# A change to a kernel

A Trainium2 kernel in Tile. Each change is traced through the code before it is run; then its result is given, and at the end why.

## The inputs

From the reference program:

~~~python
D_MODEL = 2048
BATCH = 1
SEQ = 512
DEPTH = 1
CHUNK = 64
FOX_HEADS = 8
FOX_HEAD_DIM = 128
FOX_WIDTH = FOX_HEADS * FOX_HEAD_DIM
Q_BLOCK = 128
FORGET_BIAS_INIT = 3.0
POOL_WINDOWS = (2, 4, 8, 16)
POOL_GROUPS = len(POOL_WINDOWS)
POOL_WIDTH = 1024
POOL_GROUP_DIM = POOL_WIDTH // POOL_GROUPS
N_BRANCHES = 2
IN_SPLITS = (
    FOX_WIDTH,
    2 * FOX_WIDTH,
    3 * FOX_WIDTH,
    3 * FOX_WIDTH + FOX_HEADS,
    3 * FOX_WIDTH + FOX_HEADS + POOL_WIDTH,
)
IN_COLS = 3 * FOX_WIDTH + FOX_HEADS + POOL_WIDTH + N_BRANCHES * D_MODEL
PEER_HEADS = 8
PEER_KEYS = 128
PEER_EXPERTS = PEER_KEYS * PEER_KEYS
PEER_QUERY_DIM = 256
PEER_HALF = PEER_QUERY_DIM // 2
PEER_TOPK = 16
PEER_TOKEN_BLOCK = 128
RMS_EPS = 1e-6
kernel_name = "hybrid_fox_pool_peer_block"
_drawn_inputs = setup_inputs
def setup_inputs(seed: int = 0) -> dict:
    key = jax.random.key(seed)
    ks = jax.random.split(key, 20)
    f32 = jnp.float32
    def nrm(k, shape, std):
        return jax.random.normal(k, shape, f32) * std
    return {
        "x": nrm(ks[0], (BATCH, SEQ, D_MODEL), 1.0),
        "norm1_g": 1.0 + nrm(ks[1], (DEPTH, D_MODEL), 0.02),
        "w_in": nrm(ks[2], (DEPTH, D_MODEL, IN_COLS), D_MODEL ** -0.5),
        "forget_bias": FORGET_BIAS_INIT + nrm(ks[3], (DEPTH, FOX_HEADS), 0.5),
        "q_norm_g": 1.0 + nrm(ks[4], (DEPTH, FOX_HEAD_DIM), 0.02),
        "k_norm_g": 1.0 + nrm(ks[5], (DEPTH, FOX_HEAD_DIM), 0.02),
        "pool_group_w": nrm(ks[6], (DEPTH, POOL_GROUPS, POOL_GROUP_DIM, POOL_GROUP_DIM),
                            POOL_GROUP_DIM ** -0.5),
        "pool_scale": 1.0 + nrm(ks[7], (DEPTH, POOL_WIDTH), 0.02),
        "w_branch_attn": nrm(ks[8], (DEPTH, FOX_WIDTH, D_MODEL), FOX_WIDTH ** -0.5),
        "w_branch_pool": nrm(ks[9], (DEPTH, POOL_WIDTH, D_MODEL), POOL_WIDTH ** -0.5),
        "w_out": nrm(ks[10], (DEPTH, D_MODEL, D_MODEL), D_MODEL ** -0.5),
        "norm2_g": 1.0 + nrm(ks[11], (DEPTH, D_MODEL), 0.02),
        "peer_w_query": nrm(ks[12], (DEPTH, D_MODEL, PEER_HEADS * PEER_QUERY_DIM), D_MODEL ** -0.5),
        "peer_sub_keys_1": nrm(ks[13], (DEPTH, PEER_HEADS, PEER_KEYS, PEER_HALF), PEER_HALF ** -0.5),
        "peer_sub_keys_2": nrm(ks[14], (DEPTH, PEER_HEADS, PEER_KEYS, PEER_HALF), PEER_HALF ** -0.5),
        "peer_expert_u": nrm(ks[15], (DEPTH, PEER_EXPERTS, D_MODEL), D_MODEL ** -0.5),
        "peer_expert_v": nrm(ks[16], (DEPTH, PEER_EXPERTS, D_MODEL), PEER_HEADS ** -0.5),
    }
def setup_inputs(seed=0):
    import zlib
    import numpy as np
    out = dict(_drawn_inputs(seed))
    spreads = {}
    factors = {'norm1_g': 2.707,
     'q_norm_g': 6.212,
     'k_norm_g': 5.889,
     'pool_scale': 9.072,
     'norm2_g': 8.0}
    for name, (base, spread) in spreads.items():
        noise = np.random.default_rng([zlib.crc32(name.encode()), seed]).standard_normal(out[name].shape)
        drawn = base * np.exp(spread * noise) if base else spread * noise
        out[name] = __import__('jax').numpy.asarray(drawn.astype(out[name].dtype))
    for name, factor in factors.items():
        out[name] = (out[name] * factor).astype(out[name].dtype)
    return out
~~~

## The kernel

This version passes the check below.

~~~python
import math
from contextlib import ExitStack
import numpy as np
import concourse.bacc as _bacc
import concourse.bass as bass
import concourse.tile as tile
from concourse import mybir
from concourse.bass_utils import run_bass_kernel_spmd
from concourse._compat import with_exitstack
F32 = mybir.dt.float32
F32R = mybir.dt.float32r
I32 = mybir.dt.int32
U32 = mybir.dt.uint32
BF16 = mybir.dt.bfloat16
AF = mybir.ActivationFunctionType
OP = mybir.AluOpType
AX = mybir.AxisListType
P = 128
S = 512
D = 2048
KD = D // P
H = 8
TK = 16
HK = H * TK
NTB = S // P
ND = 384
NDB = ND // P
TC = 32
NC = ND // TC
IG = 4
NIG = P // IG
LAG = 10
EPS = 1e-6
NEG = -3.0e38
WINDOWS = (2, 4, 8, 16)
LEAD = 8
@with_exitstack
def block_kernel(ctx, tc, a):
    nc = tc.nc
    ctx.enter_context(tc.manual_schedule())
    const = ctx.enter_context(tc.tile_pool(name="const", bufs=1))
    wraw = ctx.enter_context(tc.tile_pool(name="wraw", bufs=3))
    wsp = ctx.enter_context(tc.tile_pool(name="wsp", bufs=2))
    psm = ctx.enter_context(tc.tile_pool(name="psm", bufs=4, space=bass.MemoryType.PSUM))
    psx = ctx.enter_context(tc.tile_pool(name="psx", bufs=4, space=bass.MemoryType.PSUM))
    dram = ctx.enter_context(tc.tile_pool(name="dram", bufs=1, space=bass.MemoryType.DRAM))
    def lpool(name):
        es = ExitStack()
        return es, es.enter_context(tc.tile_pool(name=name, bufs=1, side="left", reuse_waits="tile"))
    def rpool(name):
        es = ExitStack()
        return es, es.enter_context(tc.tile_pool(name=name, bufs=1, side="right", reuse_waits="tile"))
    z_d = dram.tile([2 * KD, P, S], F32, name="z_d")
    ap_d = dram.tile([4, P, 4, S], F32, name="ap_d")
    x2_d = dram.tile([4, P, 4, S], F32, name="x2_d")
    x2t_d = dram.tile([P, D], F32, name="x2t_d")
    a_d = dram.tile([LAG, P, IG, ND], F32, name="a_d")
    g_d = dram.tile([NC, P, P, TC], F32, name="g_d")
    vsrc = a["v"].rearrange("(p e) d -> p e d", p=P)
    plan = []
    def flat(ap):
        return ap.rearrange("p j t -> p (j t)")
    order1 = [("g", 0), ("g", 1), ("pin", 0), ("pin", 1), ("pg", 0)] + [("pin", i) for i in range(2, 8)]
    gi = 2
    for h in range(H):
        order1 += [("q", h), ("k", h), ("v", h)] + [("g", gi + i) for i in range(3)]
        gi += 3
    order1 += [("g", i) for i in range(gi, 2 * KD)]
    src1 = dict(g="wgl", pin="wpin", q="wq", k="wk", v="wv")
    for kind, i in order1:
        plan.append((a["wpg"] if kind == "pg" else a[src1[kind]][i],
                     None if kind == "pg" else "dve" if len(plan) < 1 else "pool"))
    for i in range(KD):
        plan.append((a["wbr"][i], "pool" if i > 1 else "dve"))
        if i == 0:
            for c in (2, 3, 0):
                plan.append((flat(ap_d[c]), None))
    for i in range(KD):
        plan.append((a["wo"][i], "pool"))
    for i in range(KD):
        plan.append((a["wqu"][i], "pool"))
    seq = [("u", g) for g in range(LAG)]
    for g in range(LAG, NIG):
        seq += [("u", g), ("v", g)]
        if g - LAG < LAG:
            seq.append(("v", g - LAG))
    for n, (kind, g) in enumerate(seq):
        for i in range(4):
            eng = "pool" if i % 2 == 0 or n < LAG else "dve"
            if kind == "u":
                plan.append((a["uT"][g * IG + i], eng))
            else:
                plan.append((vsrc[:, g * IG:(g + 1) * IG, i * 512:(i + 1) * 512], eng))
    st = dict(load=0, split=0, use=0)
    raws, parts = {}, {}
    def ensure_load(n):
        while st["load"] <= min(n, len(plan) - 1):
            i = st["load"]
            raw = wraw.tile([P, D], F32, name="wraw")
            src = plan[i][0]
            if len(src.shape) == 3:
                nc.sync.dma_start(raw.rearrange("p (i d) -> p i d", i=IG), src)
            else:
                nc.sync.dma_start(raw, src)
            raws[i] = raw
            st["load"] += 1
    def ensure_split(n):
        while st["split"] <= min(n, len(plan) - 1):
            i = st["split"]
            st["split"] += 1
            eng = plan[i][1]
            if eng is None:
                n += 1
                continue
            ensure_load(i)
            raw = raws.pop(i)
            hi = wsp.tile([P, D], F32R, name="whi")
            nc.scalar.copy(hi, raw)
            lo = wsp.tile([P, D], F32R, name="wlo")
            (nc.gpsimd if eng == "pool" else nc.vector).tensor_tensor(
                lo, raw, hi.bitcast(F32), op=OP.subtract)
            parts[i] = (hi, lo)
    def next_w(ahead=1):
        n = st["use"]
        st["use"] += 1
        ensure_split(n)
        if ahead:
            ensure_load(n + 2)
            ensure_split(n + ahead)
        return parts.pop(n)
    def next_raw():
        n = st["use"]
        st["use"] += 1
        ensure_load(n)
        st["split"] = max(st["split"], n + 1)
        return raws.pop(n).rearrange("p (j t) -> p j t", j=4)
    gens = []
    def run_gens():
        for g in list(gens):
            try:
                next(g)
            except StopIteration:
                gens.remove(g)
    def mm3(ps, terms, first=True, last=True):
        n = len(terms)
        for i, (wh, wl, xh, xl) in enumerate(terms):
            nc.tensor.matmul(ps, lhsT=wh, rhs=xh, start=first and i == 0, stop=False)
            nc.tensor.matmul(ps, lhsT=wh, rhs=xl, start=False, stop=False)
            nc.tensor.matmul(ps, lhsT=wl, rhs=xh, start=False, stop=last and i == n - 1)
    def wterms(hi, lo, xh, xl, k0=0, n=KD, m=P):
        return [(hi[:, (k0 + k) * m:(k0 + k + 1) * m], lo[:, (k0 + k) * m:(k0 + k + 1) * m],
                 xh[:, k, :], xl[:, k, :]) for k in range(n)]
    def split(pool, src, shape, tag, **kw):
        hi = pool.tile(shape, F32R, name=tag + "h", **kw)
        nc.scalar.copy(hi, src)
        lo = pool.tile(shape, F32R, name=tag + "l", **kw)
        nc.vector.tensor_tensor(lo, src, hi.bitcast(F32), op=OP.subtract)
        return hi, lo
    def bank():
        return psx.tile([P, S], F32, name="psx")
    def acc_bank():
        return psm.tile([P, S], F32, name="psm")
    g1 = const.tile([P, KD], F32, name="g1")
    nc.scalar.dma_start(g1, a["g1"])
    es_h, ph = lpool("ph")
    hh = ph.tile([P, KD, S], F32R, name="hh")
    hl = ph.tile([P, KD, S], F32R, name="hl")
    es_0, p0 = rpool("p0")
    xr = []
    for c in range(4):
        t = p0.tile([P, 4, S], F32, name="x%d" % c)
        nc.sync.dma_start(t.rearrange("p j t -> p (j t)"), a["xT"][c])
        xr.append(t)
        if c == 0:
            ensure_load(0)
    ensure_load(2)
    for c in range(4):
        for j in range(4):
            k = 4 * c + j
            nc.scalar.activation(hh[:, k, :], xr[c][:, j, :], AF.Copy, scale=g1[:, k:k + 1])
            nc.vector.scalar_tensor_tensor(hl[:, k, :], xr[c][:, j, :], g1[:, k:k + 1],
                                           hh[:, k, :].bitcast(F32), op0=OP.mult, op1=OP.subtract)
        if c == 0:
            ensure_split(0)
    ensure_split(1)
    first_z = [acc_bank()]
    hi, lo = next_w(0)
    mm3(first_z[0], wterms(hi, lo, hh, hl))
    ensure_load(2)
    jp = p0.tile([P, P], I32, name="jp")
    nc.gpsimd.iota(jp, pattern=[[1, P]], base=0, channel_multiplier=-1)
    iot = const.tile([P, P], F32, name="iot")
    nc.gpsimd.iota(iot, pattern=[[1, P]], base=0, channel_multiplier=0,
                   allow_small_or_imprecise_dtypes=True)
    ident = const.tile([P, P], F32, name="ident")
    nc.vector.tensor_scalar(ident, jp, 0.0, None, op0=OP.is_equal)
    ones = const.tile([P, P], F32, name="ones")
    nc.vector.memset(ones, 1.0)
    epsc = const.tile([P, 1], F32, name="epsc")
    nc.vector.memset(epsc, EPS)
    rcnt = const.tile([P, 16], F32, name="rcnt")
    nc.vector.tensor_scalar(rcnt, iot[:, :16], 1.0, None, op0=OP.add)
    nc.vector.reciprocal(rcnt, rcnt)
    g2 = const.tile([P, KD], F32, name="g2")
    nc.scalar.dma_start(g2, a["g2"])
    psc = const.tile([P, 8], F32, name="psc")
    nc.scalar.dma_start(psc, a["psc"])
    qg = const.tile([P, 1], F32, name="qg")
    nc.scalar.dma_start(qg, a["qg"])
    nc.vector.tensor_scalar(qg, qg, float(np.float32(P ** -0.5)), None, op0=OP.mult)
    kg = const.tile([P, 1], F32, name="kg")
    nc.scalar.dma_start(kg, a["kg"])
    fb = const.tile([H, 1], F32, name="fb")
    nc.scalar.dma_start(fb, a["fb"])
    ssqx = const.tile([P, S + NTB], F32, name="ssq")
    ssq = ssqx[:, :S]
    sqs = []
    for c in range(4):
        t = p0.tile([P, 4, S], F32, name="s%d" % c, bufs=1) if c < 2 else xr[c]
        nc.scalar.activation(t, xr[c], AF.Square)
        sqs.append(t)
        if c == 1:
            nc.vector.tensor_tensor(sqs[0], sqs[0], sqs[1], op=OP.add)
    hi, lo = next_w()
    nc.vector.tensor_tensor(sqs[2], sqs[2], sqs[3], op=OP.add)
    nc.vector.tensor_tensor(sqs[0], sqs[0], sqs[2], op=OP.add)
    nc.vector.tensor_tensor(sqs[0][:, 0:2], sqs[0][:, 0:2], sqs[0][:, 2:4], op=OP.add)
    nc.vector.tensor_tensor(ssq, sqs[0][:, 0], sqs[0][:, 1], op=OP.add)
    es_0.close()
    first_z.append(acc_bank())
    mm3(first_z[1], wterms(hi, lo, hh, hl))
    es_1, p1 = rpool("p1")
    rstd = p1.tile([P, S], F32, name="rstd")
    jq = p1.tile([P, P], I32, name="jq")
    nc.gpsimd.iota(jq, pattern=[[1, P]], base=0, channel_multiplier=-1)
    mask = p1.tile([P, P], F32, name="mask")
    nc.vector.tensor_scalar(mask, jq, 0.0, 1.0e30, op0=OP.is_gt, op1=OP.mult)
    def rsqrt_of(out, tmp, ms, dst=None):
        nc.scalar.activation(out, ms, AF.Ln, bias=epsc[:, 0:1], scale=1.0)
        nc.scalar.activation(out, out, AF.Exp, scale=-0.5)
        nc.vector.tensor_tensor(tmp, out, out, op=OP.mult)
        nc.vector.scalar_tensor_tensor(tmp, ms, epsc[:, 0:1], tmp, op0=OP.add, op1=OP.mult)
        nc.vector.tensor_scalar(tmp, tmp, -0.5, 1.5, op0=OP.mult, op1=OP.add)
        nc.vector.tensor_tensor(out if dst is None else dst, out, tmp, op=OP.mult)
    def mean_bcast(sq, n, ms):
        ps = bank()
        nc.tensor.matmul(ps, lhsT=ones, rhs=sq, start=True, stop=True)
        nc.scalar.activation(ms, ps, AF.Copy, scale=1.0 / n)
    def input_norm():
        mean_bcast(ssq, D, ssq)
        t = p1.tile([P, S], F32, name="sc", bufs=4)
        rsqrt_of(rstd, t, ssq)
    def scaled(ps, tag, bufs):
        t = p1.tile([P, S], F32, name=tag, bufs=bufs)
        nc.vector.tensor_tensor(t, ps, rstd, op=OP.mult)
        return t
    def gate(i, ps):
        z = scaled(ps, "zg", 2)
        if i == 2 * KD - 1:
            nc.sync.dma_start(z_d[i], z)
        else:
            gens.append(gate_out(i, z))
    def gate_out(i, z):
        nc.sync.dma_start(z_d[i], z)
        yield
    mixes = {}
    def pool_in(i, ps):
        g, kc = divmod(i, 2)
        w = WINDOWS[g]
        raw = scaled(ps, "qkv", 3)
        cur, step = raw, 1
        while step < w:
            nxt = p1.tile([P, S], F32, name="sc", bufs=4)
            nc.scalar.copy(nxt[:, :step], cur[:, :step])
            nc.vector.tensor_tensor(nxt[:, step:], cur[:, step:], cur[:, :S - step], op=OP.add)
            cur, step = nxt, 2 * step
        m = p1.tile([P, S], F32, name="sc", bufs=4)
        nc.vector.scalar_tensor_tensor(m[:, w:], cur[:, w:], 1.0 / w, raw[:, w:],
                                       op0=OP.mult, op1=OP.subtract)
        nc.vector.tensor_tensor(m[:, :w], cur[:, :w], rcnt[:, :w], op=OP.mult)
        nc.vector.tensor_tensor(m[:, :w], m[:, :w], raw[:, :w], op=OP.subtract)
        mixes[i] = split(p1, m, [P, S], "n%d" % kc, bufs=2)
        if kc == 1:
            gens.append(pool_group(g))
    def pool_group(g):
        yield
        for dt in range(2):
            ps = bank()
            terms = []
            for kc in range(2):
                o = (2 * g + kc) * 256 + dt * P
                terms.append((pgh[:, o:o + P], pgl[:, o:o + P]) + mixes[2 * g + kc])
            mm3(ps, terms)
            ob = p1.tile([P, S], F32, name="ob", bufs=2)
            i = 2 * g + dt
            nc.scalar.activation(ob, ps, AF.Copy, scale=psc[:, i:i + 1])
            nc.scalar.dma_start(ap_d[2 + i // 4, :, i % 4, :], ob)
    input_norm()
    for i in range(2):
        gate(i, first_z[i])
    cT = p1.tile([P, NTB, H], F32, name="cT")
    cc = p1.tile([H, S], F32, name="cc")
    fraw = p1.tile([P, KD * H], F32, name="fraw")
    nc.gpsimd.dma_start(fraw, a["wfl"])
    fhi, flo = split(p1, fraw, [P, KD * H], "fw")
    def forget(ps):
        z = p1.tile([H, S], F32, name="sc", bufs=4)
        nc.vector.tensor_tensor(z, ps[:H], rstd[:H], op=OP.mult)
        nc.vector.tensor_scalar(z, z, fb[:, 0:1], None, op0=OP.add)
        e = p1.tile([H, S], F32, name="sc", bufs=4)
        nc.scalar.activation(e, z, AF.Abs)
        nc.scalar.activation(e, e, AF.Exp, scale=-1.0)
        u = p1.tile([H, S], F32, name="sc", bufs=4)
        nc.vector.tensor_scalar(u, e, 1.0, None, op0=OP.add)
        l = p1.tile([H, S], F32, name="sc", bufs=4)
        nc.scalar.activation(l, u, AF.Ln)
        nc.vector.tensor_scalar(u, u, -1.0, None, op0=OP.add)
        nc.vector.tensor_tensor(e, e, u, op=OP.subtract)
        nc.vector.tensor_tensor(l, l, e, op=OP.add)
        nc.vector.scalar_tensor_tensor(z, z, 0.0, l, op0=OP.min, op1=OP.subtract)
        nc.vector.memset(u, 1.0)
        nc.vector.tensor_tensor_scan(cc, u, z, 0.0, op0=OP.mult, op1=OP.add)
        gens.append(forget_t())
    def forget_t():
        yield
        pt = bank()
        for b in range(NTB):
            nc.tensor.transpose(pt[:, b * H:(b + 1) * H], cc[:, b * P:(b + 1) * P], ident[:H, :H])
        nc.scalar.copy(cT, pt[:, :NTB * H].rearrange("p (b h) -> p b h", h=H))
    OFF = [0, 512, 896, 1152]
    SOFF = [0, 128, 384, 768]
    qk = {}
    def qk_in(h, ps, which):
        raw = scaled(ps, "qkv", 3)
        sq = p1.tile([P, S], F32, name="sq", bufs=2)
        nc.scalar.activation(sq, raw, AF.Square)
        gens.append(qk_norm(h, raw, sq, which))
    def qk_norm(h, raw, sq, which):
        yield
        ms = p1.tile([P, S], F32, name="ms")
        mean_bcast(sq, P, ms)
        r = p1.tile([P, S], F32, name="sc", bufs=4)
        t = p1.tile([P, S], F32, name="sc", bufs=4)
        rsqrt_of(r, t, ms)
        nc.vector.scalar_tensor_tensor(t, raw, (kg if which else qg)[:, 0:1], r,
                                       op0=OP.mult, op1=OP.mult)
        qk[h, which] = split(p1, t, [P, S], "n%d" % which, bufs=2)
    def attend(h, v):
        yield
        pv = bank()
        for b in range(NTB):
            nc.tensor.transpose(pv[:, b * P:(b + 1) * P], v[:, b * P:(b + 1) * P], ident)
        vh, vl = split(p1, pv, [P, S], "v")
        pc = bank()
        nc.tensor.matmul(pc, lhsT=ident[:H, h:h + 1].to_broadcast([H, P]), rhs=cc,
                         start=True, stop=True)
        ck = p1.tile([P, S], F32, name="ck")
        nc.scalar.copy(ck, pc)
        yield
        qh, ql = qk.pop((h, 0))
        kh, kl = qk.pop((h, 1))
        pr = p1.tile([P, 1280], F32, name="pr")
        sm = p1.tile([P, NTB, 2], F32, name="sm", bufs=2)
        for b in range(NTB):
            n = (b + 1) * P
            pss = bank()
            mm3(pss[:, :n], [(qh[:, b * P:n], ql[:, b * P:n], kh[:, :n], kl[:, :n])])
            ng = pr[:, SOFF[b]:SOFF[b] + n]
            nc.vector.scalar_tensor_tensor(ng, ck[:, :n], cT[:, b, h:h + 1], pss[:, :n],
                                           op0=OP.subtract, op1=OP.subtract)
            nc.vector.tensor_tensor(ng[:, b * P:n], ng[:, b * P:n], mask, op=OP.add)
            nc.vector.tensor_reduce(sm[:, b, 0:1], ng, axis=AX.X, op=OP.min)
            nc.scalar.activation(ng, ng, AF.Exp, bias=sm[:, b, 0:1], scale=-1.0,
                                 accum_out=sm[:, b, 1:2])
        for b in range(NTB):
            n = (b + 1) * P
            ng = pr[:, SOFF[b]:SOFF[b] + n]
            nc.vector.reciprocal(sm[:, b, 1:2], sm[:, b, 1:2])
            nc.vector.tensor_scalar(ng, ng, sm[:, b, 1:2], None, op0=OP.mult)
        yield
        PH = p1.tile([P, 1280], F32R, name="PH")
        PL = p1.tile([P, 1280], F32R, name="PL")
        for kb in range(NTB):
            pt = bank()
            n = S - kb * P
            for b in range(kb, NTB):
                o = SOFF[b] + kb * P
                nc.tensor.transpose(pt[:, (b - kb) * P:(b - kb + 1) * P], pr[:, o:o + P], ident)
            o = OFF[kb]
            nc.scalar.copy(PH[:, o:o + n], pt[:, :n])
            nc.vector.tensor_tensor(PL[:, o:o + n], pt[:, :n], PH[:, o:o + n].bitcast(F32),
                                    op=OP.subtract)
        yield
        pa = bank()
        for kb in range(NTB):
            o, n = OFF[kb], S - kb * P
            mm3(pa[:, kb * P:], [(vh[:, kb * P:(kb + 1) * P], vl[:, kb * P:(kb + 1) * P],
                                  PH[:, o:o + n], PL[:, o:o + n])],
                first=kb == 0, last=kb == NTB - 1)
        ob = p1.tile([P, S], F32, name="ob", bufs=2)
        nc.scalar.copy(ob, pa)
        nc.scalar.dma_start(ap_d[h // 4, :, h % 4, :], ob)
    for n, (kind, i) in enumerate(order1):
        if n < 2:
            continue
        if kind == "pg":
            raw = next_raw().rearrange("p j t -> p (j t)")
            pgh = p1.tile([P, D], F32R, name="PH")
            nc.scalar.copy(pgh, raw)
            pgl = p1.tile([P, D], F32R, name="PL")
            nc.gpsimd.tensor_tensor(pgl, raw, pgh.bitcast(F32), op=OP.subtract)
            continue
        hi, lo = next_w()
        run_gens()
        if n == len(order1) - 1:
            ensure_load(st["use"] + 3)
        ps = acc_bank()
        mm3(ps, wterms(hi, lo, hh, hl))
        if kind == "g":
            gate(i, ps)
        elif kind == "pin":
            pool_in(i, ps)
            if i == 7:
                run_gens()
                ps = acc_bank()
                mm3(ps[:H], wterms(fhi, flo, hh, hl, m=H))
                forget(ps)
        elif kind == "v":
            gens.append(attend(i, scaled(ps, "qkv", 3)))
        else:
            qk_in(i, ps, 0 if kind == "q" else 1)
    run_gens()
    assert not gens
    es_1.close()
    es_h.close()
    es_m, pm = rpool("pm")
    es_ap, pap = lpool("pap")
    es_2, p2 = lpool("p2")
    mh = pm.tile([P, KD, S], F32R, name="mh")
    ml = pm.tile([P, KD, S], F32R, name="ml")
    aph = pap.tile([P, KD, S], F32R, name="aph")
    apl = pap.tile([P, KD, S], F32R, name="apl")
    def gates_in(cb):
        ga = p2.tile([P, S], F32, name="ga", bufs=2)
        nc.sync.dma_start(ga, z_d[cb])
        gb = p2.tile([P, S], F32, name="gb", bufs=2)
        nc.sync.dma_start(gb, z_d[KD + cb])
        return ga, gb
    apr = p2.tile([P, 4, S], F32, name="apr")
    nc.sync.dma_start(apr, ap_d[1])
    wb0 = next_w(0)
    for c in (2, 3, 0, 1):
        rv = next_raw() if c != 1 else apr
        for j in range(4):
            k = 4 * c + j
            nc.scalar.copy(aph[:, k, :], rv[:, j, :])
            nc.vector.tensor_tensor(apl[:, k, :], rv[:, j, :], aph[:, k, :].bitcast(F32),
                                    op=OP.subtract)
        ensure_load(st["use"] + 2)
    gn = gates_in(0)
    for cb in range(KD):
        hi, lo = next_w() if cb else wb0
        if cb == 0:
            ensure_split(st["use"])
        ga, gb = gn
        nc.scalar.activation(ga, ga, AF.Sigmoid)
        nc.scalar.activation(gb, gb, AF.Sigmoid)
        if cb + 1 < KD:
            gn = gates_in(cb + 1)
        pb = acc_bank()
        mm3(pb, wterms(hi, lo, aph[:, 8:], apl[:, 8:], k0=8, n=8))
        pa = acc_bank()
        mm3(pa, wterms(hi, lo, aph, apl, k0=0, n=8))
        nc.vector.tensor_tensor(gb, gb, pb, op=OP.mult)
        nc.vector.tensor_tensor(ga, ga, pa, op=OP.mult)
        nc.vector.tensor_tensor(ga, ga, gb, op=OP.add)
        nc.scalar.copy(mh[:, cb, :], ga)
        nc.vector.tensor_tensor(ml[:, cb, :], ga, mh[:, cb, :].bitcast(F32), op=OP.subtract)
    es_2.close()
    es_ap.close()
    es_x, px = lpool("px")
    es_3, p3 = lpool("p3")
    nh = px.tile([P, KD, S], F32R, name="nh")
    nl = px.tile([P, KD, S], F32R, name="nl")
    ssq2 = ssqx
    def x_in(dt):
        t = p3.tile([P, S], F32, name="xr", bufs=4)
        nc.sync.dma_start(t, a["xT"][dt // 4].rearrange("p (j t) -> p j t", j=4)[:, dt % 4, :])
        return t
    tb = [None]
    def token_major(dt, xr):
        yield
        if dt % 4 == 0:
            tb[0] = bank()
        nc.tensor.transpose(tb[0][:, dt % 4 * P:(dt % 4 + 1) * P], xr[:, ND:], ident)
        if dt % 4 == 3:
            t = p3.tile([P, S], F32, name="xt")
            nc.scalar.copy(t, tb[0])
            nc.scalar.dma_start(x2t_d[:, (dt - 3) * P:(dt + 1) * P], t)
    xn = x_in(0)
    for dt in range(KD):
        hi, lo = next_w()
        run_gens()
        xr = xn
        if dt + 1 < KD:
            xn = x_in(dt + 1)
        ps = acc_bank()
        mm3(ps, wterms(hi, lo, mh, ml))
        nc.vector.tensor_tensor(xr, xr, ps, op=OP.add)
        nc.scalar.activation(nh[:, dt, :], xr, AF.Copy, scale=g2[:, dt:dt + 1])
        nc.vector.scalar_tensor_tensor(nl[:, dt, :], xr, g2[:, dt:dt + 1],
                                       nh[:, dt, :].bitcast(F32), op0=OP.mult, op1=OP.subtract)
        if dt == 0:
            nc.scalar.activation(ssq, xr, AF.Square)
        else:
            sq = p3.tile([P, S], F32, name="sq3", bufs=2)
            nc.scalar.activation(sq, xr, AF.Square)
            nc.vector.tensor_tensor(ssq, ssq, sq, op=OP.add)
        nc.scalar.dma_start(x2_d[dt // 4, :, dt % 4, :], xr)
        gens.append(token_major(dt, xr))
    hi, lo = next_w()
    first_q = acc_bank()
    mm3(first_q, wterms(hi, lo, nh, nl))
    run_gens()
    run_gens()
    assert not gens
    es_3.close()
    es_m.close()
    es_n, pn = rpool("pn")
    es_4, p4 = rpool("p4")
    xnh = pn.tile([P, KD, ND], F32R, name="xnh")
    xnl = pn.tile([P, KD, ND], F32R, name="xnl")
    rs2 = ssq2
    rst = ssq2[:, S:]
    def second_norm():
        pt = bank()
        for b in range(NTB):
            nc.tensor.matmul(pt[:, b:b + 1], lhsT=ssq2[:, b * P:(b + 1) * P], rhs=ones[:, 0:1],
                             start=True, stop=True)
        pb = bank()
        nc.tensor.matmul(pb, lhsT=ones, rhs=ssq2[:, :S], start=True, stop=True)
        nc.scalar.activation(ssq2[:, S:], pt[:, :NTB], AF.Copy, scale=1.0 / D)
        nc.scalar.activation(ssq2[:, :S], pb, AF.Copy, scale=1.0 / D)
        t = p4.tile([P, S + NTB], F32, name="eqn")
        y = p4.tile([P, S + NTB], F32, name="eqm")
        rsqrt_of(y, t, ssq2, rs2)
    tops = p4.tile([P, NTB, HK], F32, name="tops")
    sel1 = p4.tile([P, NTB, HK], F32, name="sel1")
    sel2 = p4.tile([P, NTB, HK], F32, name="sel2")
    def topk16(jobs):
        for vals, idx, src in jobs:
            nc.vector.max(out=vals[:, 0:8], in_=src)
        for vals, idx, src in jobs:
            nc.vector.max_index(out=idx[:, 0:8], in_max=vals[:, 0:8], in_values=src)
        for vals, idx, src in jobs:
            nc.vector.match_replace(out=src, in_to_replace=vals[:, 0:8], in_values=src,
                                    imm_value=NEG)
        for vals, idx, src in jobs:
            nc.vector.max(out=vals[:, 8:16], in_=src)
        for vals, idx, src in jobs:
            nc.vector.max_index(out=idx[:, 8:16], in_max=vals[:, 8:16], in_values=src)
    def norm_gen():
        xts = {}
        def load(k):
            xts[k] = p4.tile([P, ND], F32, name="xt", bufs=4)
            nc.sync.dma_start(xts[k], x2_d[k // 4, :, k % 4, :ND])
        def mul(k):
            nc.gpsimd.tensor_tensor(xts[k], xts[k], rs2[:, :ND], op=OP.mult)
        def part(k):
            nc.scalar.activation(xts[k], xts[k], AF.Copy, scale=g2[:, k:k + 1])
            nc.scalar.copy(xnh[:, k, :], xts[k])
            nc.gpsimd.tensor_tensor(xnl[:, k, :], xts[k], xnh[:, k, :].bitcast(F32),
                                    op=OP.subtract)
        done, muls = [0, 0], 0
        for c in range(KD - 1):
            while done[1] < muls:
                part(done[1])
                done[1] += 1
            while muls < done[0]:
                mul(muls)
                muls += 1
            for _ in range(2 if c in (0, 4, 8) else 1):
                if done[0] < KD:
                    load(done[0])
                    done[0] += 1
            yield
        assert done[1] == KD
    def retrieve(h, q2, kk):
        yield
        ss = []
        for half in range(2):
            pss = bank()
            for b in range(NTB):
                nc.tensor.matmul(pss[:, b * P:(b + 1) * P], lhsT=q2[half][:, b * P:(b + 1) * P],
                                 rhs=kk[:, half, :], start=True, stop=True)
            sc = p4.tile([P, S], F32, name="s%d" % half, bufs=2)
            for b in range(NTB):
                nc.scalar.activation(sc[:, b * P:(b + 1) * P], pss[:, b * P:(b + 1) * P], AF.Copy,
                                     scale=rst[:, b:b + 1])
            ss.append(sc)
        pos = p4.tile([P, NTB, TK], U32, name="pos")
        ix = [p4.tile([P, NTB, TK], U32, name="ix%d" % i) for i in range(2)]
        prev = None
        for b in range(NTB + 1):
            jobs = []
            if prev is not None:
                cf = p4.tile([P, TK * TK], F32, name="cf")
                nc.vector.tensor_tensor(cf.rearrange("p (a b) -> p a b", a=TK),
                                        prev[0][:, :, None].to_broadcast([P, TK, TK]),
                                        prev[1][:, None, :].to_broadcast([P, TK, TK]), op=OP.add)
                jobs.append((tops[:, b - 1, h * TK:(h + 1) * TK], pos[:, b - 1, :], cf))
            if b < NTB:
                prev = []
                for half in range(2):
                    v = p4.tile([P, TK], F32, name="v%d" % half, bufs=2)
                    jobs.append((v, ix[half][:, b, :], ss[half][:, b * P:(b + 1) * P]))
                    prev.append(v)
            topk16(jobs)
            if b == 1:
                yield
        pf = pos.rearrange("p b k -> p (b k)")
        eqs = []
        for i, (op, v) in enumerate(((OP.logical_shift_right, 4), (OP.bitwise_and, 15))):
            pi = p4.tile([P, NTB * TK], U32, name="pi%d" % i)
            nc.vector.tensor_scalar(pi, pf, v, None, op0=op)
            eq = p4.tile([P, NTB * TK, TK], BF16, name="eq%s" % "nm"[i])
            eqs.append(eq)
            nc.vector.tensor_tensor(eq, pi[:, :, None].to_broadcast([P, NTB * TK, TK]),
                                    iot[:, None, :TK].to_broadcast([P, NTB * TK, TK]),
                                    op=OP.is_equal)
        for i, eq in enumerate(eqs):
            e4 = eq.rearrange("p (b k) j -> p b k j", b=NTB)
            nc.vector.tensor_tensor(e4, e4, ix[i][:, :, None, :].to_broadcast([P, NTB, TK, TK]),
                                    op=OP.mult)
        for dst, eq in zip((sel1, sel2), eqs):
            nc.vector.tensor_reduce(dst[:, :, h * TK:(h + 1) * TK],
                                    eq.rearrange("p (b k) j -> p b k j", b=NTB), axis=AX.X, op=OP.add)
    for h in range(H):
        kk = p4.tile([P, 2, P], F32, name="kk", bufs=2)
        nc.sync.dma_start(kk, a["keys"][h])
        q2 = []
        for half in range(2):
            if h == 0 and half == 0:
                ps = first_q
            else:
                hi, lo = next_w()
                run_gens()
                ps = acc_bank()
                mm3(ps, wterms(hi, lo, nh, nl))
                if h == 0:
                    second_norm()
                    gens.append(norm_gen())
                    run_gens()
            q = p4.tile([P, S], F32, name="qa", bufs=3)
            nc.scalar.copy(q, ps)
            q2.append(q)
        gens.append(retrieve(h, q2, kk))
    es_x.close()
    es_r, prow = lpool("prow")
    gidx = prow.tile([P, HK], I32, name="gidx")
    ggat = prow.tile([P, HK], F32, name="ggat")
    gact = prow.tile([P, HK], F32, name="gact")
    tok = prow.tile([P, D], F32, name="tok")
    nc.sync.dma_start(tok, x2t_d)
    g2b = prow.tile([P, D], F32, name="row", bufs=2)
    nc.sync.dma_start(g2b, a["g2r"].to_broadcast([P, D]))
    es_5, p5 = lpool("p5")
    idT = []
    def finish_topk():
        mx = p4.tile([P, NTB * H], F32, name="mx")
        t3 = tops.rearrange("p b (h k) -> p (b h) k", k=TK)
        nc.vector.tensor_copy(mx, t3[:, :, 0])
        nc.vector.tensor_tensor(t3, t3, mx[:, :, None].to_broadcast([P, NTB * H, TK]),
                                op=OP.subtract)
        yield
        yield
        yield
        nc.scalar.activation(t3, t3, AF.Exp)
        yield
        nc.vector.tensor_reduce(mx, t3, axis=AX.X, op=OP.add)
        nc.vector.reciprocal(mx, mx)
        nc.vector.tensor_tensor(t3, t3, mx[:, :, None].to_broadcast([P, NTB * H, TK]), op=OP.mult)
        nc.vector.tensor_copy(ggat, tops[:, NDB, :])
        ef = p4.tile([P, HK], F32, name="ef")
        nc.vector.scalar_tensor_tensor(ef, sel1[:, NDB, :], float(P), sel2[:, NDB, :],
                                       op0=OP.mult, op1=OP.add)
        nc.vector.tensor_copy(gidx, ef)
    def transpose_ids():
        for nm, src in (("i1T", sel1), ("i2T", sel2), ("gT", tops)):
            t = p5.tile([P, ND], F32, name=nm)
            pt = bank()
            for b in range(NDB):
                nc.tensor.transpose(pt[:, b * P:(b + 1) * P], src[:, b, :], ident)
            nc.scalar.copy(t, pt[:, :ND])
            idT.append(t)
    QS = 4
    def gate_gen():
        while len(gens) > 1:
            yield
        nc.vector.scalar_tensor_tensor(tok, tok, rst[:, NDB:NDB + 1], g2b, op0=OP.mult, op1=OP.mult)
        yield from finish_topk()
        yield
        yield
        transpose_ids()
        es_4.close()
        es_g, pstg = rpool("pstg")
        yield
        i1T, i2T, gT = idT
        stg = None
        todo = []
        for q in range(ND // 4 + QS):
            if q < ND // 4:
                t0 = 4 * q
                o1 = p5.tile([P, 4, P], F32, name="o1", bufs=QS)
                if q % 2 == 0:
                    for j in range(4):
                        nc.scalar.activation(o1[:, j, :], iot, AF.Abs, scale=-1.0,
                                             bias=i1T[:, t0 + j:t0 + j + 1])
                    nc.scalar.activation(o1, o1, AF.Relu, scale=-1.0, bias=ones[:, 0:1])
                else:
                    nc.vector.tensor_tensor(o1, iot[:, None, :].to_broadcast([P, 4, P]),
                                            i1T[:, t0:t0 + 4, None].to_broadcast([P, 4, P]),
                                            op=OP.is_equal)
                o2 = p5.tile([P, 4, P], F32, name="o2", bufs=QS)
                for j in range(4):
                    t = t0 + j
                    nc.vector.tensor_scalar(o2[:, j, :], iot, i2T[:, t:t + 1], gT[:, t:t + 1],
                                            op0=OP.is_equal, op1=OP.mult)
                todo.append((q, o1, o2))
            if q % QS == QS - 1:
                yield
                for qq, o1, o2 in todo:
                    if qq % (TC // 4) == 0:
                        stg = pstg.tile([P, P, TC], F32, name="stg", bufs=2)
                    pg = bank()
                    for j in range(4):
                        nc.tensor.matmul(pg[:, j * P:(j + 1) * P], lhsT=o1[:, j, :],
                                         rhs=o2[:, j, :], start=True, stop=True)
                    r = 4 * (qq % (TC // 4))
                    nc.scalar.copy(stg[:, :, r:r + 4].rearrange("p i t -> p t i"),
                                   pg.rearrange("p (t i) -> p t i", t=4))
                    if r + 4 == TC:
                        nc.scalar.dma_start(g_d[qq * 4 // TC], stg)
                todo = []
        es_g.close()
    row = dict(n=0, steps=0, live=[])
    NROW = 2 * HK
    NSTEP = 2 * P - LEAD - 4
    def row_use():
        n, r = row["live"].pop(0)
        j = n % HK
        if n < HK:
            nc.vector.scalar_tensor_tensor(r, r, 1.0, tok, op0=OP.mult, op1=OP.mult,
                                           accum_out=gact[:, j:j + 1])
            if n == HK - 1:
                nc.scalar.activation(gact, gact, AF.Gelu_apprx_tanh)
                nc.vector.tensor_tensor(gact, gact, ggat, op=OP.mult)
                nc.sync.dma_start(tok, x2t_d)
        else:
            nc.vector.scalar_tensor_tensor(tok, r, gact[:, j:j + 1], tok, op0=OP.mult, op1=OP.add)
            if n == NROW - 1:
                nc.sync.dma_start(a["yg"], tok)
    def row_load():
        n = row["n"]
        row["n"] += 1
        j = n % HK
        r = prow.tile([P, D], F32, name="row", bufs=2)
        nc.gpsimd.indirect_dma_start(out=r, out_offset=None, in_=a["u"] if n < HK else a["v"],
                                     in_offset=bass.IndirectOffsetOnAxis(ap=gidx[:, j:j + 1], axis=0))
        row["live"].append((n, r))
    def rows_load():
        row["steps"] += 1
        want = min(NROW, -(-(row["steps"] - LEAD) * NROW // NSTEP))
        while row["n"] < want:
            if len(row["live"]) == 2:
                row_use()
            row_load()
    def rows_use():
        while len(row["live"]) > 1 or (row["live"] and row["n"] == NROW):
            row_use()
    def u_tile(g, i, at):
        rows_load()
        hi, lo = next_w()
        run_gens()
        rows_use()
        ps = acc_bank()
        mm3(ps[:, :ND], wterms(hi, lo, xnh, xnl))
        nc.scalar.activation(at, ps[:, :ND], AF.Gelu_apprx_tanh)
    gens.append(gate_gen())
    for g in range(LAG):
        for i in range(IG):
            at = p5.tile([P, ND], F32, name="as", bufs=2)
            u_tile(g, i, at)
            nc.scalar.dma_start(a_d[g, :, i, :], at)
    while gens:
        run_gens()
    es_5.close()
    es_6, p6 = lpool("p6")
    es_7, p7 = rpool("p7")
    acc = p6.tile([P, KD, ND], F32, name="acc")
    for q in range(4):
        nc.scalar.dma_start(acc[:, 4 * q:4 * q + 4, :], x2_d[q][:, :, :ND])
    def g_in(g):
        gt = p7.tile([P, NC, IG, TC], F32, name="gt", bufs=2)
        nc.sync.dma_start(gt.rearrange("p c i t -> p c (i t)"),
                          g_d[:, :, g * IG:(g + 1) * IG, :].rearrange("c p i t -> p c (i t)"))
        return gt
    def h_tiles():
        return (p6.tile([P, IG, ND], F32R, name="h5h", bufs=2),
                p6.tile([P, IG, ND], F32R, name="h5l", bufs=2))
    def h_make(i, at, gt, hp):
        nc.vector.tensor_tensor(at.rearrange("p (c t) -> p c t", t=TC),
                                at.rearrange("p (c t) -> p c t", t=TC), gt[:, :, i, :],
                                op=OP.mult)
        nc.scalar.copy(hp[0][:, i, :], at)
        nc.vector.tensor_tensor(hp[1][:, i, :], at, hp[0][:, i, :].bitcast(F32), op=OP.subtract)
    def h_later(i, at, gt, hp):
        h_make(i, at, gt, hp)
        yield
    def v_tile(g, s, hp, first, last):
        rows_load()
        hi, lo = next_w()
        run_gens()
        rows_use()
        terms = [[(hi[:, i * 512 + j * P:i * 512 + (j + 1) * P],
                   lo[:, i * 512 + j * P:i * 512 + (j + 1) * P],
                   hp[0][:, i, :], hp[1][:, i, :]) for i in range(IG)] for j in range(4)]
        if s == 0:
            pss = [bank() for _ in range(4)]
            for i in range(IG):
                for j in range(4):
                    mm3(pss[j][:, :ND], [terms[j][i]], first=i == 0, last=i == IG - 1)
        else:
            pss = []
            for j in range(4):
                ps = acc_bank()
                mm3(ps[:, :ND], terms[j])
                pss.append(ps)
        for j in range(4):
            dt = 4 * s + j
            nc.vector.tensor_tensor(acc[:, dt, :], acc[:, dt, :], pss[j][:, :ND], op=OP.add)
        if last:
            nc.sync.dma_start(a["yd"][:, 4 * s:4 * s + 4, :], acc[:, 4 * s:4 * s + 4, :])
    gts = {}
    tail = seq[LAG:]
    def prefetch(n):
        if n < len(tail):
            kind, g = tail[n]
            if kind == "u" or g < LAG:
                gts[g] = g_in(g)
    prefetch(0)
    hps = {}
    sps = {}
    def spilled(g, i):
        at = p7.tile([P, ND], F32, name="sp", bufs=2)
        nc.sync.dma_start(at, a_d[g, :, i, :])
        sps[g, i] = at
    for n, (kind, g) in enumerate(tail):
        if kind == "u":
            hps[g] = h_tiles()
            for i in range(IG):
                at = p7.tile([P, ND], F32, name="at", bufs=3)
                u_tile(g, i, at)
                if i < IG - 1:
                    gens.append(h_later(i, at, gts[g], hps[g]))
                else:
                    h_make(i, at, gts[g], hps[g])
        else:
            nxt = tail[n + 1] if n + 1 < len(tail) else None
            spill = nxt is not None and nxt[0] == "v"
            prefetch(n + 1)
            if spill:
                hps[nxt[1]] = h_tiles()
                spilled(nxt[1], 0)
            for s in range(4):
                if spill and s > 0:
                    gens.append(h_later(s - 1, sps.pop((nxt[1], s - 1)), gts[nxt[1]], hps[nxt[1]]))
                if spill and s < 3:
                    spilled(nxt[1], s + 1)
                v_tile(g, s, hps[g], True, n == len(tail) - 1)
            if spill:
                h_make(3, sps.pop((nxt[1], 3)), gts[nxt[1]], hps[nxt[1]])
    while row["live"]:
        row_use()
    assert row["n"] == NROW
    es_7.close()
    es_6.close()
    es_r.close()
    es_n.close()
_SHAPES = dict(
    xT=(4, P, 4 * S), g1=(P, KD), g2=(P, KD), g2r=(1, D), psc=(P, 8), qg=(P, 1), kg=(P, 1), fb=(H, 1),
    wq=(H, P, D), wk=(H, P, D), wv=(H, P, D), wfl=(P, KD * H), wpin=(8, P, D),
    wgl=(2 * KD, P, D), wpg=(P, D), wbr=(KD, P, D), wo=(KD, P, D), wqu=(KD, P, D),
    keys=(H, P, 2, P), uT=(P, P, D), u=(P * P, D), v=(P * P, D))
def build():
    nc = _bacc.Bacc("TRN2", target_bir_lowering=False, num_devices=1)
    aps = {n: nc.dram_tensor(n, s, F32, kind="ExternalInput").ap() for n, s in _SHAPES.items()}
    aps["yd"] = nc.dram_tensor("yd", (P, KD, ND), F32, kind="ExternalOutput").ap()
    aps["yg"] = nc.dram_tensor("yg", (P, D), F32, kind="ExternalOutput").ap()
    with tile.TileContext(nc) as tc:
        block_kernel(tc, aps)
    return nc
def _cols(w):
    k, n = w.shape
    return np.ascontiguousarray(
        w.reshape(k // P, P, n // P, P).transpose(2, 1, 0, 3).reshape(n // P, P, k))
def layout(x, norm1_g, w_in, forget_bias, q_norm_g, k_norm_g, pool_group_w, pool_scale,
           w_branch_attn, w_branch_pool, w_out, norm2_g, peer_w_query, peer_sub_keys_1,
           peer_sub_keys_2, peer_expert_u, peer_expert_v):
    con = np.ascontiguousarray
    wi = w_in[0]
    u = peer_expert_u[0]
    return dict(
        xT=con(x[0].T.reshape(4, 4, P, S).transpose(0, 2, 1, 3).reshape(4, P, 4 * S)),
        g1=con(norm1_g[0].reshape(KD, P).T), g2=con(norm2_g[0].reshape(KD, P).T),
        g2r=con(norm2_g[0].reshape(1, D)), psc=con(pool_scale[0].reshape(8, P).T), qg=con(q_norm_g[0].reshape(P, 1)),
        kg=con(k_norm_g[0].reshape(P, 1)), fb=con(forget_bias[0].reshape(H, 1)),
        wq=_cols(wi[:, :1024]), wk=_cols(wi[:, 1024:2048]), wv=_cols(wi[:, 2048:3072]),
        wfl=con(wi[:, 3072:3080].reshape(KD, P, H).transpose(1, 0, 2).reshape(P, KD * H)),
        wpin=_cols(wi[:, 3080:4104]), wgl=_cols(wi[:, 4104:8200]),
        wpg=con(pool_group_w[0].reshape(4, 2, P, 256).transpose(2, 0, 1, 3).reshape(P, D)),
        wbr=_cols(np.concatenate([w_branch_attn[0], w_branch_pool[0]], 0)),
        wo=_cols(w_out[0]), wqu=_cols(peer_w_query[0]),
        keys=con(np.stack([peer_sub_keys_1[0].transpose(0, 2, 1),
                           peer_sub_keys_2[0].transpose(0, 2, 1)], 2)),
        uT=con(u.reshape(P, P, KD, P).transpose(1, 3, 2, 0).reshape(P, P, D)),
        u=con(u), v=con(peer_expert_v[0]))
def kernel(**inputs):
    arrays = layout(**{k: np.asarray(v) for k, v in inputs.items()})
    r = run_bass_kernel_spmd(build(), [arrays], core_ids=[0]).results[0]
    yd = np.asarray(r["yd"]).transpose(1, 0, 2).reshape(D, ND).T
    return np.ascontiguousarray(np.concatenate([yd, np.asarray(r["yg"])], 0)[None])
~~~

## The check

Each version is built for the chip and then run in the instruction-level simulator with its race detector on. The run must end, and the outputs must be finite and agree with the reference within bounds. A version can fail by a data race, a semaphore race, a deadlock, NaN or inf, wrong values, a read of memory that it has not written, or a refusal by the build. The simulator fills memory that was never written with NaN and refuses most reads of bytes that still belong to an earlier tile. Tile gives a tile its slot at its first write; tiles of one tag take their slots in the order in which the code first writes them, while other ready work may be reordered; a deadlock over slots is found when the kernel is built.

## Change 1, to the kernel above

~~~diff
--- before.py
+++ after.py
@@ -29,11 +29,11 @@
 NC = ND // TC
 IG = 4
 NIG = P // IG
-LAG = 10
+LAG = 11
 EPS = 1e-6
 NEG = -3.0e38
 WINDOWS = (2, 4, 8, 16)
-LEAD = 8
+LEAD = 14
 @with_exitstack
 def block_kernel(ctx, tc, a):
     nc = tc.nc
@@ -167,21 +167,19 @@
     hl = ph.tile([P, KD, S], F32R, name="hl")
     es_0, p0 = rpool("p0")
     xr = []
+    ensure_load(0)
     for c in range(4):
         t = p0.tile([P, 4, S], F32, name="x%d" % c)
         nc.sync.dma_start(t.rearrange("p j t -> p (j t)"), a["xT"][c])
         xr.append(t)
-        if c == 0:
-            ensure_load(0)
     ensure_load(2)
+    ensure_split(0)
     for c in range(4):
         for j in range(4):
             k = 4 * c + j
             nc.scalar.activation(hh[:, k, :], xr[c][:, j, :], AF.Copy, scale=g1[:, k:k + 1])
             nc.vector.scalar_tensor_tensor(hl[:, k, :], xr[c][:, j, :], g1[:, k:k + 1],
                                            hh[:, k, :].bitcast(F32), op0=OP.mult, op1=OP.subtract)
-        if c == 0:
-            ensure_split(0)
     ensure_split(1)
     first_z = [acc_bank()]
     hi, lo = next_w(0)
@@ -454,8 +452,8 @@
         for j in range(4):
             k = 4 * c + j
             nc.scalar.copy(aph[:, k, :], rv[:, j, :])
-            nc.vector.tensor_tensor(apl[:, k, :], rv[:, j, :], aph[:, k, :].bitcast(F32),
-                                    op=OP.subtract)
+            (nc.vector if c != 1 else nc.gpsimd).tensor_tensor(
+                apl[:, k, :], rv[:, j, :], aph[:, k, :].bitcast(F32), op=OP.subtract)
         ensure_load(st["use"] + 2)
     gn = gates_in(0)
     for cb in range(KD):
@@ -672,9 +670,8 @@
         nc.vector.tensor_copy(mx, t3[:, :, 0])
         nc.vector.tensor_tensor(t3, t3, mx[:, :, None].to_broadcast([P, NTB * H, TK]),
                                 op=OP.subtract)
-        yield
-        yield
-        yield
+        for _ in range(5):
+            yield
         nc.scalar.activation(t3, t3, AF.Exp)
         yield
         nc.vector.tensor_reduce(mx, t3, axis=AX.X, op=OP.add)
@@ -798,8 +795,6 @@
     es_6, p6 = lpool("p6")
     es_7, p7 = rpool("p7")
     acc = p6.tile([P, KD, ND], F32, name="acc")
-    for q in range(4):
-        nc.scalar.dma_start(acc[:, 4 * q:4 * q + 4, :], x2_d[q][:, :, :ND])
     def g_in(g):
         gt = p7.tile([P, NC, IG, TC], F32, name="gt", bufs=2)
         nc.sync.dma_start(gt.rearrange("p c i t -> p c (i t)"),
@@ -839,8 +834,8 @@
         for j in range(4):
             dt = 4 * s + j
             nc.vector.tensor_tensor(acc[:, dt, :], acc[:, dt, :], pss[j][:, :ND], op=OP.add)
-        if last:
-            nc.sync.dma_start(a["yd"][:, 4 * s:4 * s + 4, :], acc[:, 4 * s:4 * s + 4, :])
+            if last and j % 2 == 1:
+                nc.sync.dma_start(a["yd"][:, dt - 1:dt + 1, :], acc[:, dt - 1:dt + 1, :])
     gts = {}
     tail = seq[LAG:]
     def prefetch(n):
@@ -856,6 +851,9 @@
         nc.sync.dma_start(at, a_d[g, :, i, :])
         sps[g, i] = at
     for n, (kind, g) in enumerate(tail):
+        if n == 1:
+            for q in range(4):
+                nc.sync.dma_start(acc[:, 4 * q:4 * q + 4, :], x2_d[q][:, :, :ND])
         if kind == "u":
             hps[g] = h_tiles()
             for i in range(IG):
~~~

### Trace

1. Hunks in order.
 - `LAG` 10→11: `a_d` leading dimension, `seq`, `tail`, the engine choice in `plan`. `LEAD` 8→14: start step of the row gathers, and `NSTEP`.
 - Start: `ensure_load(0)` precedes the four x loads; `ensure_split(0)` precedes the `hh`/`hl` loop (`wraw`, `whi`, `wlo`).
 - `apl` subtraction for c=1 goes to GpSimd.
 - `finish_topk`: three yields become five before Exp.
 - `acc` load leaves the scalar queue before the tail and goes to the sync queue inside the tail at n==1.
 - `yd` store: one per s becomes two per s, each of two dt rows.

2. Does LAG=11 still visit every group once? NIG=32. `seq` begins with u0..u10. Then g=11 gives u11, v11, and since 0<11, v0. A middle trip, g=21, gives u21, v21, v10. At g=22, 22-11=11 is not below 11, so only u22, v22; the last is u31, v31. The v set is 11..31 plus 0..10, which is 32 groups. `tail = seq[LAG:]` starts at u11. `a_d` is sized by LAG, so `a_d[10]` is legal. Plan order and consumption both follow `seq`, four tiles per entry. This closes.

3. Can the spill path lose a tile? At v11 the next entry is v0, so `spill` holds: `prefetch(n + 1)` fills `gts[0]` because 0<LAG, `h_tiles()` makes `hps[0]`, and `spilled(0,0)` reads `a_d[0,:,0,:]`. For s=1..3, `h_later(s-1)` runs in `v_tile`'s `run_gens`; piece 3 is made after the loop. At v0 the next is u12, so no spill, and `prefetch` loads `gts[12]`. At v21 the spill is v10; at v10 the next is u22. At v22 the next is u23, with no spill. At v31 `nxt` is None. At most two `gt` and two h pairs are live at once, matching bufs=2.

4. Is `gidx` written before the first gather reads it? In `u_tile` the order is `rows_load()`, `next_w()`, `run_gens()`, `rows_use()`. `norm_gen` has 15 yields; it has had 15 `next` calls by the end of the query loop (one when appended, then 14 query tiles), so step 1 ends it. `retrieve(6)` had two calls and ends at step 1; `retrieve(7)` needs three, so it ends at step 3. `gate_gen` sits behind it in the list, sees `len(gens)` of 1 at step 3, scales `tok` and reaches the first of five yields. The yields are at steps 3,4,5,6,7; Exp at step 8; the reduction, `ggat` and `gidx` at step 9. The previous version wrote `gidx` at step 7.

5. First gather: `want = -(-(steps - 14) * 256 // 238)`. Up to step 14 it is at most 0. At step 15 it is 2, so two `row_load` calls read `gidx[:,0:1]` and `gidx[:,1:2]`, written at step 9. Their `row` slots: `g2b` holds one of two and its last reader is the `tok` scaling at step 3. The margin grew from two steps (7 against 9) to six.

6. Do all 256 rows get used? Calls of `rows_load` are 128 u tiles plus 128 v tiles, 256. At step 252, 238*256/238 = 256, so `row["n"]` reaches NROW and `rows_use` drains. A step that raises `want` by 2 starts with at most one live row: if there is one, it loads one, then `len(live)==2` forces `row_use`, then loads the next. Two slots suffice. `ggat` and scaled `tok` precede row 127's use. The final assert holds.

7. Does the longer `gate_gen` outlast its pools? After step 9 it yields at 9 and 10; step 11 transposes ids, closes `es_4`, opens `pstg` and yields. Steps 12 to 36 take the 25 yields of q=3,7,...,99, and step 37 closes `es_g`. There are 44 u steps before `es_5.close()`, and `while gens` covers any remainder. No p4 allocation follows step 11: `ef` is at step 9. `g_d` is fully traced before `g_in`. Between the subtraction and Exp nothing else touches `tops`, since the last retrieve ended at step 3.

8. Start order: load 0 takes a `wraw` slot, then x0..x3, then loads 1 and 2 fill three slots. `ensure_split(0)` pops raw 0, already loaded; plan[0] is "dve", so scalar copies `hi` and vector writes `lo`. `ensure_split(1)` takes the second `wsp` pair. `next_w(0)` finds parts[0]. The later `next_w()` wants load 3, whose slot is raw 0's, released by instructions traced earlier. Scalar waits only on raw 0's DMA, first on sync. Could a cycle form? None: each instruction waits only on earlier-traced ones.

9. GpSimd subtraction for c=1: inputs `apr` (SBUF F32) and `aph[:,k,:].bitcast(F32)`, output `apl` F32R in SBUF; no PSUM operand, which the Trainium skill forbids for GpSimd. Four instructions, k=4..7, each after scalar's copy of the same k. The reader is the `pa` matmul of cb=0, traced later, so Tile makes the PE wait. The port sharing with VectorE costs time only. Shapes and dtypes match the pool-engine `lo` splits.

10. `acc` move: who writes `acc` before its first read? Tail entry 0 is u11: it writes `at`, `h5h`, `h5l` and never `acc`. Entry 1 is v11, and `if n == 1` stands ahead of the branch, so all 16 dt rows are loaded before `v_tile` reads `acc[:, dt, :]`. Entry 1 occurs once, so sums are not overwritten later.

11. Queue change for `acc`: the loads sit on sync among weight loads. They wait for p5's former bytes, whose users (o1, o2, `as`, ids) were all traced before `es_5.close()`, and for `x2_d`, written in the out-projection. Nothing they wait on comes later on sync. DMA completion is not queue order, as the Trainium skill says, but Tile's tracked semaphore covers the vector adds. Left pool `p6` has the same tags and sizes, so no space growth; `h5h` merely gets written before `acc`.

12. `yd` store: inside the j loop, at j=1 it stores dt=4s, 4s+1 and at j=3 4s+2, 4s+3, after their adds. For s=3, dt=15 gives rows 14:16. All 16 rows are covered without overlap. Only the final v31 passes `last`, after every other group has been added.

13. Weighing: no fault emerged. The riskiest new access is the first read of `acc`, closed by `if n == 1` preceding the v11 tile; the next is the `gidx` read at step 15, closed by the write at step 9. The forecast is a pass.

Verdict before the run: it passes the check (chance of passing: 93 in 100).

### Result

The version passed the check.

## Why change 1 passed

A near version read memory that it had not written, or went out of bounds:

~~~text
RuntimeError: Attempt to read data for sbuf tensor gidx_9195 (id: 919) accessed memory that's potentially conflicting with
  - nh_6361 (line 481, id: 603)
~~~

From that version to this one:

~~~diff
--- before.py
+++ after.py
@@ -34,5 +34,5 @@
 NEG = -3.0e38
 WINDOWS = (2, 4, 8, 16)
-LEAD = 8
+LEAD = 14
 @with_exitstack
 def block_kernel(ctx, tc, a):
~~~

The version holds because the first gather comes after the write of its indices. `gidx` is written at the end of `finish_topk`, and the change moves that write later with `for _ in range(5):` in place of three yields. Counting calls of `u_tile`, `gate_gen` starts `finish_topk` at step 3, yields at steps 3 to 7, runs Exp at step 8 and writes `gidx` at step 9. With `LEAD = 14`, `want` first exceeds 0 at step 15, where it is ceil(256/238) = 2.

The near version differs only in `LEAD = 8`. There NSTEP is 244, so step 9 already wants ceil(256/244) = 2 rows. `u_tile` calls `rows_load()` before `run_gens()`, so both gathers of step 9 are written in the code ahead of that step's `nc.vector.tensor_copy(gidx, ef)`. The message names `gidx_9195` as read while its bytes could still conflict with `nh_6361`, a tile of the closed `px` pool: `gidx` had no write of its own. The rule comes from the code and the message: a producer traced after its reader gives that reader no dependence. In the earlier passing kernel three yields put the write at step 7, ahead of step 9.

The trace in hindsight. The forecast was right. Steps 4 and 5 decided it, with the write of `gidx` at step 9 and the first read at step 15. A recount agrees: `norm_gen` ends at step 1, `retrieve(7)` at step 3, and 256 - 14 - 4 = 238. The margin of six steps is also right. No step that the verdict rests on is false. One aside in step 9 is: the `apl` subtraction works on rows of 512 elements and the pool-engine `lo` splits on rows of 2048, so their dtypes match but their shapes do not. The near run supports the count: at `LEAD = 8` the read falls in step 9 itself, before `run_gens()`. The pass also settles the doubts about the moved `acc` load, the split `yd` store and the GpSimd subtraction as far as the checker goes; nothing here was run on a chip.

To carry over. When a change adds yields to a generator that produces an index tile, recount the step of its write against the step of the first gather, including whether the gather is called before or after the generators within one step.
